# A change to a kernel

A Trainium2 kernel in raw Bass. Each change is traced through the code before it is run; then its result is given, and at the end why.

## The inputs

From the reference program:

~~~python
D_MODEL = 1024
BATCH = 1
SEQ = 256
DEPTH = 1
HEAD_DIM = 64
DIL_PAIRS = ((128, 1), (512, 4), (2048, 16))
DIL_HEADS_PER_GROUP = 4
DIL_HEADS = DIL_HEADS_PER_GROUP * len(DIL_PAIRS)
DIL_WIDTH = DIL_HEADS * HEAD_DIM
DIL_OUT_WIDTH = DIL_HEADS_PER_GROUP * HEAD_DIM
SWA_WINDOW = 128
SWA_Q_HEADS = 8
SWA_KV_HEADS = 2
SWA_Q_WIDTH = SWA_Q_HEADS * HEAD_DIM
SWA_KV_WIDTH = SWA_KV_HEADS * HEAD_DIM
ROPE_THETA = 500000.0
ROPE_DIM = HEAD_DIM // 4
D_FF = 4 * D_MODEL
BLOCK = 128
EPS = 1e-6
NEG = -1e30
IN_SIZES = (DIL_WIDTH, DIL_WIDTH, DIL_WIDTH, SWA_Q_WIDTH, SWA_KV_WIDTH, SWA_KV_WIDTH, D_MODEL, D_MODEL)
IN_WIDTH = sum(IN_SIZES)
DEPTH_2 = 2
MIX_WIDTH = D_MODEL
DIFF_WIDTH = MIX_WIDTH // 2
DIFF_HEADS = DIFF_WIDTH // (2 * HEAD_DIM)
SWA_WIDTH = MIX_WIDTH - DIFF_WIDTH
SWA_Q_HEADS_2 = SWA_WIDTH // HEAD_DIM
SWA_GROUP = SWA_Q_HEADS_2 // SWA_KV_HEADS
WINDOW = 128
D_FF_2 = ((8 * D_MODEL // 3 + 127) // 128) * 128
ROPE_THETA_2 = 10000.0
LN_EPS = 1e-5
def setup_inputs(seed=0):
    out = dict(first_inputs(seed))
    for name, value in second_inputs(seed + 1).items():
        if name != "x":
            out[name + "_2"] = value
    return out
def setup_inputs(seed=0):
    import zlib
    import numpy as np
    out = dict(_drawn_inputs(seed))
    spreads = {}
    factors = {'ln1_g': 8.0,
     'q_norm_a': 8.0,
     'k_norm_a': 8.0,
     'q_norm_b': 8.0,
     'k_norm_b': 8.0,
     'sinks': 64.0,
     'ln2_g': 9.488,
     'diff_lambda_2': 2.891,
     'diff_subln_g_2': 8.0,
     'swa_sink_2': 64.0}
    for name, (base, spread) in spreads.items():
        noise = np.random.default_rng([zlib.crc32(name.encode()), seed]).standard_normal(out[name].shape)
        drawn = base * np.exp(spread * noise) if base else spread * noise
        out[name] = __import__('jax').numpy.asarray(drawn.astype(out[name].dtype))
    for name, factor in factors.items():
        out[name] = (out[name] * factor).astype(out[name].dtype)
    return out
~~~

## The kernel

This version passes the check below. Parts that the changes do not touch are left out, as marked.

~~~python
import math
from contextlib import ExitStack
import numpy as np
import concourse.bass as bass
from concourse import mybir
P = 128
TOK = 256
TT = TOK // P
DM = 1024
KD = DM // P
HD = 64
N1 = 5120
# ... lines 13 to 21 left out
KV = 2
# ... lines 23 to 35 left out
SLOTS = 3
BW = 512
STRIP = (3, 3, 2)
S1 = N1 // BW
S1_GATES = QKV1 // BW
S1_SOLID = 7
STEP_BLOCKS = (1, 1, 1, 1, 1, 1, 1, 1, 1, 1, 2, 2, 2, 2, 2, 2, 2, 0)
NORMS = ((24, 0), (24, 0), (10, QB1), (10, QB1))
MLP_S = FF1 // BW
FFN_H = BW // 2
FFN_S = FF2 // FFN_H
# ... lines 47 to 50 left out
T_MLP = T_WOUT1 + 2
T_LAYER = T_MLP + 2 * MLP_S
L_PROJ = FFN_S
L_WOUT = L_PROJ + S2
L_FFN2 = L_WOUT + 2
L_TRIPLES = L_FFN2 + FFN_S
Y_PARTS = 7
UNITS = 16
# ... lines 59 to 68 left out
def build(nc, x, positions, ln1_g, w_in, q_norm_a, k_norm_a, q_norm_b, k_norm_b, sinks, w_branch_a,
# ... lines 70 to 86 left out
    with ctx:
        def sb(name, shape, dt=F32):
            return ctx.enter_context(nc.sbuf_tensor(name, shape, dt))
        def sem(name):
            return ctx.enter_context(nc.semaphore(name))
        raw = [sb(f"raw{j}", [P, 4, BW]) for j in range(SLOTS)]
        whi = [sb(f"whi{j}", [P, 4, BW], F32R) for j in range(SLOTS)]
        wlo = [sb(f"wlo{j}", [P, 4, BW], F32R) for j in range(SLOTS)]
        xres = sb("xres", [P, TT, DM])
# ... lines 96 to 108 left out
        ident = sb("ident", [P, P])
# ... lines 110 to 125 left out
        rstd = sb("rstd", [P, 24])
        stats = sb("stats", [P, TT, 2, 6])
        mv = sb("mv", [P, TT, 2])
# ... lines 129 to 135 stand in the diff
        sink1 = sb("sink1", [P, 8])
        sink2 = sb("sink2", [P, LAYERS, 8])
        sinkc = sb("sinkc", [P, 8])
# ... lines 139 to 155 left out
        ps = ctx.enter_context(nc.psum_tensor("ps", [P, 8, BW], F32))
        loaded = [sem(f"loaded{j}") for j in range(SLOTS)]
        hi_done = [sem(f"hi_done{j}") for j in range(SLOTS)]
# ... lines 159 to 164 stand in the diff
        g_loaded = sem("g_loaded")
        ident_ready = sem("ident_ready")
        mask_pool = sem("mask_pool")
# ... lines 168 to 188 left out
        top_ready = sem("top_ready")
        e_ready = sem("e_ready")
# ... lines 191 to 224 left out
        def load(sp, slot, t, dst, src, inc=32):
            if not isinstance(t, int) or t > 0:
                sp.wait_ge(lo_done[slot], t)
            sp.dma_start(dst, src).then_inc(loaded[slot], inc)
        def load_strip(sp, t, w, col, width):
            k = 0
            for j, n in enumerate(STRIP):
                load(sp, j, t, raw[j][:, 0:n, 0:width], w[:, k:k + n, ds(col, width)])
                k += n
        def load_ffn_in(sp, t, w, l, s):
            for j in range(2):
                load(sp, j, t, raw[j][:, :, FFN_H:BW], w[l, :, 4 * j:4 * j + 4, ds(s * FFN_H + FF2, FFN_H)], 16)
                sp.dma_start(raw[j][:, :, 0:FFN_H], w[l, :, 4 * j:4 * j + 4, ds(s * FFN_H, FFN_H)]).then_inc(loaded[j], 16)
        def load_ffn_out(sp, t, w, l, s):
            load(sp, 2, t, raw[2][:, :, :].rearrange("p (k h) n -> p k (h n)", h=2), w[l, s, :, :, :])
        def load_down(sp, t, s):
            k = 0
            for j, n in enumerate((2, 1, 1)):
                load(sp, j, t, raw[j][:, 0:2 * n, :].rearrange("p (k h) n -> p k (h n)", h=2),
                     w_down_r[s, :, k:k + n, :])
                k += n
        def load_ln(sp, l, j):
            n = XT1 * (l + 1) + (0, 1, 3)[j]
            sp.wait_ge(xt_src, 4 * n + 4)
            sp.dma_start(ln_g[:, :], ln_g_2[l, j, :].partition_broadcast(P)).then_inc(g_loaded, 16)
# ... lines 250 to 255 stand in the diff
            load_ffn_out(sp, t + 1, wo, l, 1)
            load_ln(sp, l, 2 * f)
            with sp.Fori(3, FFN_S) as s:
                load_ffn_in(sp, t + s, wi, l, s)
                load_ffn_out(sp, t + s - 1, wo, l, s - 1)
        def load_strip2(sp, t, l, j, slots):
            col, width = PROJ2[j]
            for q in slots:
                k = sum(STRIP[:q])
                load(sp, q, t, raw[q][:, 0:STRIP[q], 0:width], w_in2_r[l, :, k:k + STRIP[q], col:col + width])
        block = ctx.enter_context(nc.Block())
        @block.sync
        def _(sp):
            for t in range(TT):
                sp.dma_start(xres[:, t, :], x_r[:, t, :]).then_inc(x_loaded[t], 16)
# ... lines 271 to 274 left out
            load(sp, 0, T_BRANCH, raw[0][:, :, :].rearrange("p (k h) n -> p k (h n)", h=2), wa_r[:, 0:2, :])
# ... lines 276 to 303 left out
            for t in range(TT):
                sp.wait_ge(xt_src, 4 * (XT1 + XT1 * LAYERS) + 2 * t + 2)
                sp.dma_start(out_r[:, t, :], xres[:, t, :]).then_inc(stored, 16)
            sp.wait_ge(stored, 16 * TT)
        def split_hi(act, slot, t, n, width=BW):
# ... lines 309 to 311 left out
            act.activation(whi[slot][:, 0:n, 0:width], raw[slot][:, 0:n, 0:width], ACT.Copy).then_inc(hi_done[slot], 1)
        def split_hi_halves(act, slot, t):
            act.wait_ge(loaded[slot], 32 * (t + 1))
            act.wait_ge(used[slot], t)
            for h in range(2):
                act.activation(whi[slot][:, 2 * h:2 * h + 2, :], raw[slot][:, 2 * h:2 * h + 2, :],
                               ACT.Copy).then_inc(hi_half if h == 0 else hi_done[slot], 1)
        def split_lo_halves(dve, slot, t, part):
            for h in range(2):
                if h == 0:
                    dve.wait_ge(hi_half, part)
                else:
                    dve.wait_ge(hi_done[slot], t + 1)
                dve.tensor_tensor(wlo[slot][:, 2 * h:2 * h + 2, :], raw[slot][:, 2 * h:2 * h + 2, :],
                                  whi[slot][:, 2 * h:2 * h + 2, :].bitcast(F32),
                                  ALU.subtract).then_inc(lo_half if h == 0 else lo_done[slot], 1)
        def split_lo(dve, slot, t, n, width=BW):
            dve.wait_ge(hi_done[slot], t + 1)
            dve.tensor_tensor(wlo[slot][:, 0:n, 0:width], raw[slot][:, 0:n, 0:width],
                              whi[slot][:, 0:n, 0:width].bitcast(F32), ALU.subtract).then_inc(lo_done[slot], 1)
        def split_round(split, eng, t, width=BW, after=(3, 3), after_width=BW):
            split(eng, 2, t, STRIP[2], width)
            split(eng, 0, t + 1, after[0], after_width)
            split(eng, 1, t + 1, after[1], after_width)
        def rsqrt(pool, dst, src, scale, eps, done):
# ... lines 337 to 348 stand in the diff
                    split_lo(pool, 2, T, STRIP[2])
        def rms_pool(pool, i):
            for t in range(TT):
# ... lines 352 to 354 left out
        def _(pool):
# ... lines 356 to 358 left out
            pool.memset(ident[:, :], 0.0)
            pool.drain()
            pool.affine_select(out=ident[:, :], in_=ident[:, :], compare_op=ALU.not_equal, fill=1.0,
# ... lines 362 to 368 left out
            pool.dma_start(sink1[:, :], sinks[0, :].partition_broadcast(P)).then_inc(const_loaded, 16)
# ... lines 370 to 376 left out
            pool.drain()
# ... lines 378 to 384 left out
            pool.drain().then_inc(mask_pool, 1)
# ... lines 386 to 388 left out
            for s in range(S1_GATES, S1):
                pool.wait_ge(proj_out, 2 * s + 2)
                g = gates[:, :, (s - S1_GATES) * BW:(s - S1_GATES + 1) * BW]
                pool.tensor_scalar(g, g, 0.5, 0.5, ALU.mult, ALU.add).then_inc(gate_half, 1)
            rms_pool(pool, 1)
            with pool.Fori(0, LAYERS) as l:
                q = 3 * l
                norm_pool(pool, q, T_LAYER + L_TRIPLES * l + L_PROJ, STRIP[1], True)
                split_lo(pool, 2, T_LAYER + L_TRIPLES * l + L_WOUT, STRIP[2])
                pool.wait_ge(o_out, UNITS * (l + 1) + UNITS // 2)
                pool.tensor_tensor(square[:, 0:TT * BW].rearrange("p (t n) -> p t n", t=TT), heads_out[:, :, 0:BW],
                                   heads_out[:, :, 0:BW], ALU.mult).then_inc(dsq, 1)
                pool.wait_ge(dsum_ready, l + 1)
                pool.tensor_tensor(drs[:, :], dss[:, :], per_head[:, :].to_broadcast([P, TT * 4]), ALU.mult)
                pool.drain()
                pool.tensor_scalar(drs[:, :], drs[:, :], 1.0, EPS2, ALU.mult, ALU.add)
                pool.drain()
                pool.tensor_tensor(drs[:, :], drs[:, :], half[:, 0:TT * 4], ALU.pow)
                for by in range(2):
                    pool.drain()
                    for k in range(TT):
                        v = heads_out[:, k, 0:BW].rearrange("p (h d) -> p h d", d=2 * HD)
                        m = pool.tensor_tensor(v, v, drs[:, 4 * k:4 * k + 4].unsqueeze(2).to_broadcast([P, 4, 2 * HD])
# ... lines 412 to 418 stand in the diff
            for n in STEP_BLOCKS:
                blocks.append(range(at, at + n))
                at += n
# ... lines 422 to 428 stand in the diff
            reads = {ends[3 * s + 2] + 1: S1_SOLID + s for s in range(S1 - S1_SOLID)}
            return blocks, splits, reads
        def xt_act(act, n, tiles=KD, toks=range(TT)):
# ... lines 432 to 438 left out
        def paired(ap, heads):
            return ap.rearrange("p (g r d) -> p r g d", r=KV, d=HD)[:, heads // 4]
        def read_strip(act, done, parts, banks, func=ACT.Copy, scale=1.0):
            act.wait_ge(used[2], done)
            for t in range(TT):
                for col, width, dst in parts:
                    src, d = ps[:, banks[t], col:col + width], dst(t)
                    if len(d.shape) == 3:
                        src = src.rearrange("p (g d) -> p g d", d=HD)
                    m = act.activation(d, src, func, scale=scale)
# ... lines 449 to 463 left out
        def read_proj2(act, t, j):
            col, width = PROJ2[j]
# ... lines 466 to 480 left out
        def width_of(first, u):
            if first and u < UNITS // 2:
                return DIL_G * P * (u % TT + 1)
            if first:
                return KV * P * (u % TT + 1)
            return 2 * TOK
        def exps(act, first, base, u):
            act.wait_ge(top_ready, base + u + 1)
            i = u % 4
            e = ebuf[u % 3]
            if u < UNITS // 2:
                if first:
                    w = width_of(first, u)
                    act.activation(e[:, 0:w], e[:, 0:w], ACT.Exp, bias=ntop[:, i, 0:1],
                                   accum_out=den[:, i, 0:1]).then_inc(e_ready, 1)
                    return
                for r in range(2):
                    o = act.activation(e[:, r * TOK:(r + 1) * TOK], set_of(first, u)[:, r * BW:r * BW + TOK],
                                       ACT.Exp, bias=ntop[:, i, r:r + 1], scale=SCALE, accum_out=den[:, i, r:r + 1])
                o.then_inc(e_ready, 1)
                return
            w = width_of(first, u) // KV
# ... lines 503 to 509 stand in the diff
            if u >= 2:
                act.wait_ge(o_ready, base + u - 1)
            act.activation(ptb[u % 2][:, 0:w], set_of(first, u)[:, 0:w], ACT.Copy).then_inc(pt_out, 1)
        def head_square(act, i):
# ... lines 514 to 516 left out
            act.drain()
            act.activation(square[:, 0:heads * HD], proj[:, i % 2, col:col + heads * HD], ACT.Square).then_inc(head_sq, 1)
        def rms_act(act, i, toks=range(TT)):
            for t in toks:
                if i > 0:
                    act.wait_ge(res_ready, t + 1)
                act.activation(normed[:, t, :], xres[:, t, :], ACT.Square,
                               accum_out=mv[:, t, 1:2]).then_inc(rms_sum, 1)
        def hidden_act(act, g, done, par, ffn, tile0=None, toks=range(TT)):
            w = FFN_H if ffn else BW
            for t in toks:
                if tile0 is not None and t == 0:
                    act.wait_ge(in_tile0, tile0)
                elif tile0 is not None or t == 0:
                    act.wait_ge(used[1 if ffn else 2], done)
                act.activation(hid_a[:, t, 0:w], ps[:, 2 * par + t, 0:w], ACT.Silu if ffn else ACT.Relu).then_inc(hid_act, 1)
# ... lines 533 to 538 left out
        def ffn_act(act, t, g, f, after):
            def step(s, par, n=(4, 4), first=False):
                if not first:
                    hidden_act(act, g + s - 1, t + s, 1 - par, True)
                split_hi(act, 2, t + s - 1, 4)
# ... lines 544 to 550 stand in the diff
            step(1, 1, first=True)
            step(2, 0)
            with act.Fori(3, FFN_S - 2, 2) as s:
                step(s, 1)
                step(s + 1, 0)
            step(FFN_S - 2, 1)
            hidden_act(act, g + FFN_S - 2, t + FFN_S - 1, 1, True)
            split_hi(act, 2, t + FFN_S - 2, 4)
            ht_act(act, g + FFN_S - 2, 1, True)
            split_hi(act, 0, t + FFN_S, after[0])
            split_hi_halves(act, 2, t + FFN_S - 1)
            for i in range(TT):
                hidden_act(act, g + FFN_S - 1, t + FFN_S, 0, True, f + 1, (i,))
                ht_act(act, g + FFN_S - 1, 0, True, (i,))
            split_hi(act, 1, t + FFN_S, after[1])
        def mlp_split(split, eng, t, s, mid, after):
            split(eng, 2, t + 2 * s - 1, 2)
            mid()
            split(eng, 0, t + 2 * s, 4)
            split(eng, 1, t + 2 * s, 2)
# ... lines 571 to 574 left out
        def _(act):
# ... lines 576 to 583 left out
            for s in range(S1_SOLID):
# ... lines 585 to 589 left out
                if s == 2:
# ... lines 591 to 594 left out
                    act.activation(dexp[:, :, :], dsum[:, :, :], ACT.Exp).then_inc(lam_exp, 1)
# ... lines 596 to 599 left out
            read_gate(act, S1_GATES)
            read_qk(act, 0, range(6), 4, QK1_TILES, 4)
            _, splits, reads = gate_plan()
# ... lines 603 to 609 stand in the diff
                if i < UNITS:
                    exps(act, True, 0, i)
                if 1 <= i <= UNITS:
                    read_pt(act, True, 0, i - 1)
                if i < UNITS:
                    for j, s, n in splits.get(i, []):
# ... lines 616 to 622 left out
            split_hi(act, 2, T_WOUT1, STRIP[2])
# ... lines 624 to 626 left out
            split_hi(act, 2, T_WOUT1 + 1, STRIP[2])
# ... lines 628 to 645 left out
            split_hi(act, 2, T_LAYER - 1, 2)
            split_hi(act, 0, T_LAYER, 4)
            xt_act(act, XT1, toks=(0,))
            split_hi(act, 1, T_LAYER, 4)
            with act.Fori(0, LAYERS) as l:
                t, g, n = T_LAYER + L_TRIPLES * l, MLP_S + 2 * FFN_S * l, XT1 * (l + 1)
                xt_act(act, n, toks=(1,))
                ffn_act(act, t, g, 2 * l, STRIP)
                xt_act(act, n + 1, toks=(0,))
                split_hi(act, 2, t + L_PROJ, STRIP[2])
                xt_act(act, n + 1, toks=(1,))
                for j in range(S2):
# ... lines 658 to 664 stand in the diff
                    if j > 0:
                        split_hi(act, 2, t + L_PROJ + j, STRIP[2], PROJ2[j][1])
                    split_hi(act, 0, t + L_PROJ + j + 1, 3, after)
# ... lines 668 to 682 left out
                ffn_act(act, t + L_FFN2, g + FFN_S, 2 * l + 1, (4, 4))
                xt_act(act, n + 4, toks=(0,))
        def xt_dve(dve, n, tiles=KD, toks=range(TT)):
            for t in toks:
                for b in range(2):
# ... lines 688 to 690 left out
                    dve.tensor_tensor(xt_lo[:, ks, tok], ps[:, 2 * t + b, 0:m * P].rearrange("p (k n) -> p k n", k=m),
                                      xt_hi[:, ks, tok].bitcast(F32), ALU.subtract).then_inc(xt_lo_done, 1)
        def maxima(dve, first, base, u):
            if u >= 3:
                dve.wait_ge(pt_ready, base + u - 2)
            dve.wait_ge(s_ready, base + u + 1)
            i = u % 4
# ... lines 698 to 704 stand in the diff
                    n = w // DIL_G
                    dve.tensor_tensor_reduce(e[:, 0:w].rearrange("p (g n) -> p g n", g=DIL_G),
                                             s[:, 0:w].rearrange("p (g n) -> p g n", g=DIL_G),
                                             mask[:, 0:DIL_G, TOK - n:TOK], SCALE, -3e38, ALU.add, ALU.max, top[:, i, 0:1])
                    dve.drain()
                    dve.tensor_scalar(ntop[:, i, 0:1], top[:, i, 0:1], -1.0, None, ALU.mult).then_inc(top_ready, 1)
                    return
                dve.tensor_reduce(top[:, i, :], s.rearrange("p (r n) -> p r n", r=2)[:, :, 0:TOK], AX.X, ALU.max)
                dve.drain()
                dve.tensor_scalar(ntop[:, i, :], top[:, i, :], -SCALE, None, ALU.mult).then_inc(top_ready, 1)
                return
            w = width_of(first, u) // KV
            kind = 3 if first else 4 + u % TT
            for r in range(KV):
# ... lines 719 to 728 stand in the diff
            if first and u < UNITS // 2:
                dve.reciprocal(rden[:, i, 0:1], den[:, i, 0:1])
                return
            if u >= UNITS // 2:
                dve.tensor_tensor(den[:, i, :], den[:, i, :], esink[:, i, :], ALU.add)
                dve.drain()
# ... lines 735 to 737 left out
            dve.drain()
            dve.tensor_tensor(rden[:, i, 1:2], rden[:, i, 1:2], lamc[:, :], ALU.mult)
        def read_out(dve, first, base, u):
            dve.wait_ge(o_ready, base + u + 1)
            o, qt = ps[:, 6 + u % 2, :], u % TT
            if not first and u < UNITS // 2:
                h = u // TT
                dve.tensor_scalar(second[:, :], o[:, 2 * HD:4 * HD], rden[:, u % 4, 1:2], None, ALU.mult)
                dve.drain()
                dve.scalar_tensor_tensor(heads_out[:, qt, h * 2 * HD:(h + 1) * 2 * HD], o[:, 0:2 * HD],
                                         rden[:, u % 4, 0:1], second[:, :], ALU.mult, ALU.subtract).then_inc(o_out, 1)
# ... lines 749 to 763 left out
        def rotate(dve, x1, x2, cos, sin, t1, t2, t3, t4):
# ... lines 765 to 768 left out
            dve.drain()
            dve.tensor_tensor(x1, t1, t2, ALU.subtract)
            return dve.tensor_tensor(x2, t3, t4, ALU.add)
        def norm_heads(dve, i):
# ... lines 773 to 777 left out
            dve.drain()
# ... lines 779 to 784 left out
            dve.drain()
# ... lines 786 to 790 left out
        def rotate_strip(dve, l, j):
            col = PROJ2[j][0]
            heads = 2 if col == SK2 else 8
            dve.drain()
            dve.wait_ge(proj_out, 2 * (S1 + S2 * l + j) + 2)
            for t in range(TT):
# ... lines 797 to 799 left out
                if t > 0:
                    dve.drain()
                m = rotate(dve, v[:, :, 0, :], v[:, :, 1, :], c, s, *tmp)
            m.then_inc(roped, 1)
        def rms_dve(dve, i, toks=range(TT)):
            dve.wait_ge(g_loaded, 16 * (i + 1))
            for t in toks:
                dve.wait_ge(rms_rstd, 2 * i + t + 1)
                dve.scalar_tensor_tensor(normed[:, t, :], xres[:, t, :], lrs[:, t:t + 1], ln_g[:, :],
                                         ALU.mult, ALU.mult).then_inc(xt_src, 2)
        def hidden_dve(dve, g, par, ffn, toks=range(TT)):
            w = FFN_H if ffn else BW
            for t in toks:
                dve.wait_ge(hid_act, 2 * g + t + 1)
                other = ps[:, 2 * par + t, w:2 * w] if ffn else hid_a[:, t, 0:w]
                dve.tensor_tensor(hid_b[:, t, 0:w], hid_a[:, t, 0:w], other, ALU.mult).then_inc(hid_ready, 1)
        def ht_dve(dve, g, par, ffn, toks=range(TT)):
            k = (FFN_H if ffn else BW) // P
            for t in toks:
                tok = slice(t * P, (t + 1) * P)
                dve.wait_ge(ht_hi_done, 2 * g + t + 1)
                dve.tensor_tensor(ht_lo[:, 0:k, tok], ps[:, 2 * par + t, 0:k * P].rearrange("p (k n) -> p k n", k=k),
                                  ht_hi[:, 0:k, tok].bitcast(F32), ALU.subtract).then_inc(ht_lo_done, 1)
        def ffn_dve(dve, t, g, f, after0):
            def step(s, par, n=(4, 4), first=False):
                if not first:
                    hidden_dve(dve, g + s - 1, 1 - par, True)
                split_lo(dve, 2, t + s - 1, 4)
                ht_dve(dve, g + s - 1, 1 - par, True)
                split_lo(dve, 0, t + s + 1, n[0])
                split_lo(dve, 1, t + s + 1, n[1])
            split_lo_halves(dve, 0, t + 1, 2 * f + 1)
            hidden_dve(dve, g, 0, True)
            split_lo(dve, 1, t + 1, 4)
            step(1, 1, first=True)
            step(2, 0)
            with dve.Fori(3, FFN_S - 2, 2) as s:
                step(s, 1)
                step(s + 1, 0)
            step(FFN_S - 2, 1)
            hidden_dve(dve, g + FFN_S - 2, 1, True)
            split_lo(dve, 2, t + FFN_S - 2, 4)
            ht_dve(dve, g + FFN_S - 2, 1, True)
            split_lo(dve, 0, t + FFN_S, after0)
            split_lo_halves(dve, 2, t + FFN_S - 1, 2 * f + 2)
# ... lines 845 to 850 stand in the diff
                if ffn and (t, h) != (1, 1):
                    dve.wait_ge(y_part, parts + 2 * t + h + 1)
                elif t == 0:
# ... lines 854 to 856 left out
                dve.scalar_tensor_tensor(xs, y, (0.5 if ffn else 1.0) / ALPHA, xs, ALU.mult, ALU.add)
            def stat(t, h):
                dve.drain()
                dve.bn_stats(stats[:, t, h, :], xres[:, t, h * BW:(h + 1) * BW])
            def centre(t):
                dve.drain()
                dve.bn_aggr(mv[:, t, :], stats[:, t, :, :].rearrange("p h n -> p (h n)")).then_inc(var_ready, 1)
                dve.drain()
                if t == 0:
                    dve.wait_ge(g_loaded, 32 * (q + 2))
                dve.scalar_tensor_tensor(xres[:, t, :], xres[:, t, :], mv[:, t, 0:1], ln_g[:, :], ALU.subtract, ALU.mult)
            def scale(t):
                dve.drain()
                dve.wait_ge(lrs_ready, 2 * q + t + 1)
                for h in range(2):
                    cols = slice(h * BW, (h + 1) * BW)
                    dve.scalar_tensor_tensor(xres[:, t, cols], xres[:, t, cols], lrs[:, t:t + 1], ln_b[:, cols],
                                             ALU.mult, ALU.add).then_inc(xt_src, 1)
# ... lines 875 to 893 left out
        def angles(dve):
# ... lines 895 to 897 left out
            dve.drain()
# ... lines 899 to 901 left out
            dve.drain()
            dve.tensor_scalar(turns[:, :, :], ang[:, :, :], 1.0 / (2 * math.pi), ROUND, ALU.mult, ALU.add)
            dve.drain()
            dve.tensor_scalar(turns[:, :, :], turns[:, :, :], ROUND, None, ALU.subtract)
            for c in TWO_PI:
                dve.drain()
                dve.scalar_tensor_tensor(ang[:, :, :], turns[:, :, :], -c, ang[:, :, :], ALU.mult, ALU.add)
            dve.drain()
            dve.tensor_scalar(ang[:, :, :], ang[:, :, :], PI_LOW, -PI_LOW, ALU.min, ALU.max)
            dve.drain()
            dve.scalar_tensor_tensor(part[:, :, :], ang[:, :, :], -1.0, ang[:, :, :], ALU.mult, ALU.min)
            dve.drain()
            dve.tensor_scalar(part[:, :, :], part[:, :, :], math.pi / 2, None, ALU.add).then_inc(ang_ready, 1)
        def stride_masks(dve):
            for b, bits in enumerate((3, 15)):
                dve.tensor_scalar(dist4[:, b, :], dist[:, :], bits, None, ALU.bitwise_and)
            dve.drain()
# ... lines 919 to 923 left out
        def lambdas_sums(dve):
            dve.tensor_tensor(dprod[:, :, :, :], dlam[:, :, 0:4:2, :], dlam[:, :, 1:4:2, :], ALU.mult)
            dve.drain()
# ... lines 927 to 933 left out
        def _(dve):
# ... lines 935 to 959 left out
            _, splits, _ = gate_plan()
            dve.wait_ge(mask_pool, 1)
            for i in range(UNITS + 2):
                if i < UNITS:
                    maxima(dve, True, 0, i)
                if 1 <= i <= UNITS:
                    reciprocals(dve, True, 0, i - 1)
                if i >= 2:
# ... lines 968 to 976 stand in the diff
                        split_lo(dve, j, s, n)
            dve.drain().then_inc(xt_src, 4)
            xt_dve(dve, 1, 6)
            split_lo(dve, 1, T_BRANCH, 4)
            split_lo(dve, 2, T_BRANCH, 4)
            dve.wait_ge(gate_half, S1 - S1_GATES)
            dve.wait_ge(used[0], T_BRANCH + 1)
            for t in range(TT):
                dve.tensor_tensor(mixed[:, t, :], ps[:, 2 * t:2 * t + 2, :].rearrange("p b n -> p (b n)"),
                                  gates[:, t, 0:DM], ALU.mult)
            split_lo(dve, 0, T_WOUT1, 3)
            for t in range(TT):
                if t == 0:
                    dve.wait_ge(branch_tile0, 1)
                else:
                    split_lo(dve, 1, T_WOUT1, 3)
                    dve.wait_ge(used[2], T_BRANCH + 1)
                dve.tensor_tensor(mix_b[:, t, :], ps[:, 4 + 2 * t:6 + 2 * t, :].rearrange("p b n -> p (b n)"),
                                  gates[:, t, DM:2 * DM], ALU.mult)
                if t == 1:
                    xt_dve(dve, 2, toks=(0,))
                dve.drain()
# ... lines 999 to 1008 left out
            dve.tensor_tensor(xres[:, 0, BW:DM], xres[:, 0, BW:DM], ps[:, 2, :], ALU.add).then_inc(res_ready, 1)
# ... lines 1010 to 1012 left out
            dve.tensor_tensor(xres[:, 1, BW:DM], xres[:, 1, BW:DM], ps[:, 3, :], ALU.add).then_inc(res_ready, 1)
# ... lines 1014 to 1030 left out
            for t in range(TT):
                if t == 0:
                    dve.wait_ge(y_part, 2)
                else:
                    split_lo(dve, 0, T_LAYER, 4)
                    xt_dve(dve, XT1, toks=(0,))
                    dve.wait_ge(used[2], T_LAYER)
# ... lines 1038 to 1040 left out
            with dve.Fori(0, LAYERS) as l:
# ... lines 1042 to 1057 left out
                for i in range(UNITS + 2):
# ... lines 1059 to 1062 left out
                    if i >= 2:
                        if i == UNITS + 1:
                            dve.drain()
# ... lines 1066 to 1072 left out
                dve.drain().then_inc(xt_src, 4)
                xt_dve(dve, n + 2)
                split_lo(dve, 0, t + L_WOUT + 1, 3)
                split_lo(dve, 1, t + L_WOUT + 1, 3)
                dve.wait_ge(used[2], t + L_WOUT + 1)
                for k in range(TT):
                    xs = xres[:, k, 0:BW]
# ... lines 1080 to 1086 stand in the diff
            for t in range(TT):
                o, tok = ps[:, banks[t], 0:width], slice(t * P, (t + 1) * P)
                pe.matmul(o, hi[:, k, tok], whi[slot][:, b, 0:width], start=start, stop=False)
                pe.matmul(o, hi[:, k, tok], wlo[slot][:, b, 0:width], start=False, stop=False)
                m = pe.matmul(o, lo[:, k, tok], whi[slot][:, b, 0:width], start=False, stop=stop)
            return m
        def tile_mm(pe, hi, lo, k, slot, b, t, bank, start, stop, width=BW):
            o, tok = ps[:, bank, 0:width], slice(t * P, (t + 1) * P)
            pe.matmul(o, hi[:, k, tok], whi[slot][:, b, 0:width], start=start, stop=False)
            pe.matmul(o, hi[:, k, tok], wlo[slot][:, b, 0:width], start=False, stop=False)
            return pe.matmul(o, lo[:, k, tok], whi[slot][:, b, 0:width], start=False, stop=stop)
        def strip_block(pe, t, k, banks, width=BW):
            slot = 0 if k < 3 else 1 if k < 6 else 2
            b = k - sum(STRIP[:slot])
            if b == 0:
                pe.wait_ge(lo_done[slot], t + 1)
            m = block_mm(pe, xt_hi, xt_lo, k, slot, b, banks, k == 0, k == KD - 1, width)
            if b == STRIP[slot] - 1:
                m.then_inc(used[slot], 1)
        def strip(pe, t, banks, width=BW, between=None, at=2):
            for k in range(KD):
                strip_block(pe, t, k, banks, width)
                if between is not None and k == at:
# ... lines 1110 to 1112 left out
        def xt_tile_pe(pe, n, t, src, tiles=KD):
            for b in range(2):
                pe.wait_ge(xt_src, 4 * n + 2 * t + b + 1)
# ... lines 1116 to 1122 stand in the diff
            for t in range(TT):
# ... lines 1124 to 1130 stand in the diff
                        m.then_inc(used[slot], 1)
                    if t == 0 and k == at:
                        xt_tile_pe(pe, n, 1, src)
        def last_strip(pe, T, bank0):
            for t in range(TT):
                for k in range(KD):
                    slot = 0 if k < 3 else 1 if k < 6 else 2
                    b = k - sum(STRIP[:slot])
                    if t == 0 and b == 0:
                        pe.wait_ge(lo_done[slot], T + 1)
                    m = tile_mm(pe, xt_hi, xt_lo, k, slot, b, t, bank0 + t, k == 0, k == KD - 1)
                    if t == 1 and b == STRIP[slot] - 1:
# ... lines 1143 to 1145 left out
        def xt_pe(pe, n, src, tiles=KD):
            for t in range(TT):
                xt_tile_pe(pe, n, t, src, tiles)
            pe.wait_ge(xt_lo_done, 4 * n + 4)
        def qk_pe(pe, base, events, bank0, banks, src, tiles):
# ... lines 1151 to 1185 left out
        def turn_probs(pe, first, base, u):
            pe.wait_ge(e_ready, base + u + 1)
# ... lines 1188 to 1222 left out
        def ffn_in_chunk(pe, t, par, slot, between=None, part=None):
            if part is None:
                pe.wait_ge(lo_done[slot], t + 1)
            for b in range(4):
                if part is not None and b == 0:
                    pe.wait_ge(lo_half, part)
                if part is not None and b == 2:
                    pe.wait_ge(lo_done[slot], t + 1)
# ... lines 1231 to 1236 left out
        def last_in_chunk(pe, t, par, g):
            pe.wait_ge(lo_done[1], t + 1)
# ... lines 1239 to 1244 left out
        def down(pe, t, slots, g, first, last):
            pe.wait_ge(ht_lo_done, 2 * g + 2)
            for slot, ks in slots:
                pe.wait_ge(lo_done[slot], t + 1)
# ... lines 1249 to 1253 left out
        def last_down_ffn(pe, t, g):
            for i in range(TT):
                pe.wait_ge(ht_lo_done, 2 * g + i + 1)
                if i == 0:
                    pe.wait_ge(lo_done[2], t + 1)
# ... lines 1259 to 1267 left out
        def last_down(pe, t, slots, g, par, ffn):
            hid_tile_pe(pe, g, par, 0, ffn)
            for i in range(TT):
                pe.wait_ge(ht_lo_done, 2 * g + i + 1)
                for slot, ks in slots:
                    if i == 0:
                        pe.wait_ge(lo_done[slot], t + 1)
# ... lines 1275 to 1279 left out
                    if i == 1:
                        m.then_inc(used[slot], 1)
                if i == 0:
# ... lines 1283 to 1295 stand in the diff
                step(s, 1)
                step(s + 1, 0)
            step(FFN_S - 2, 1)
            ffn_in_chunk(pe, t + FFN_S - 1, 0, 0, lambda: hid_tr_pe(pe, g + FFN_S - 2, 1, True))
            down(pe, t + FFN_S - 2, FFN_DOWN, g + FFN_S - 2, False, False)
            last_in_chunk(pe, t + FFN_S - 1, 0, g + FFN_S - 1)
            last_down_ffn(pe, t + FFN_S - 1, g + FFN_S - 1)
        @block.tensor
        def _(pe):
            pe.wait_ge(ident_ready, 1)
            first_strip(pe, 0, normed, 0, STRIP)
# ... lines 1307 to 1338 left out
            pe.wait_ge(lo_done[0], T_BRANCH + 1)
# ... lines 1340 to 1343 left out
            for t in range(TT):
                for slot in (1, 2):
                    if t == 0:
                        pe.wait_ge(lo_done[slot], T_BRANCH + 1)
# ... lines 1348 to 1367 left out
            with pe.Fori(0, LAYERS) as l:
# ... lines 1369 to 1376 left out
                for j in range(S2):
                    if j >= 2:
                        pe.wait_ge(proj_out, out0 + 2 * (j - 1))
                    if j == 0:
                        first_strip(pe, n + 1, xres, t + L_PROJ, STRIP, at=6)
                        continue
                    strip(pe, t + L_PROJ + j, pair(j % 2), PROJ2[j][1],
                          between=(lambda: turn(*turns[j])) if j in turns else None, at=5 if j == S2 - 1 else 2)
                pe.wait_ge(qk_out, qk + QK2_BANKS)
                for i in range(UNITS + 2):
# ... lines 1387 to 1390 left out
                    if i < UNITS:
                        scores(pe, False, base, i)
                    if i >= 2:
# ... lines 1394 to 1400 stand in the diff
        'diff_subln_g_2', 'swa_sink_2', 'ffn1_w_in_2', 'ffn1_w_out_2', 'ffn2_w_in_2', 'ffn2_w_out_2', 'ln_g_2',
        'ln_b_2']
def kernel(**inputs):
# ... lines 1404 to 1415 left out
~~~

## The check

Each version is built for the chip and then run in the instruction-level simulator with its race detector on. The run must end, and the outputs must be finite and agree with the reference within bounds. A version can fail by a data race, a semaphore race, a deadlock, NaN or inf, wrong values, a read of memory that it has not written, or a refusal by the build. The simulator fills memory that was never written with NaN and refuses most reads of bytes that still belong to an earlier tile.

## Change 1, to the kernel above

~~~diff
--- before.py
+++ after.py
@@ -129,7 +129,8 @@
         lrs = sb("lrs", [P, TT])
         top = sb("top", [P, 4, 2])
         ntop = sb("ntop", [P, 4, 2])
-        dsink = sb("dsink", [P, 4, 2])
+        nsink = sb("nsink", [P, 4, 2])
+        scratch = sb("scratch", [P, 1])
         esink = sb("esink", [P, 4, 2])
         den = sb("den", [P, 4, 2])
         rden = sb("rden", [P, 4, 2])
@@ -159,6 +160,7 @@
         lo_done = [sem(f"lo_done{j}") for j in range(SLOTS)]
         hi_half = sem("hi_half")
         lo_half = sem("lo_half")
+        lo_first = sem("lo_first")
         used = [sem(f"used{j}") for j in range(SLOTS)]
         x_loaded = [sem(f"x_loaded{t}") for t in range(TT)]
         const_loaded = sem("const_loaded")
@@ -250,6 +252,8 @@
             sp.dma_start(ln_b[:, :], ln_b_2[l, j, :].partition_broadcast(P)).then_inc(g_loaded, 16)
         def load_ffn(sp, t, f, l):
             wi, wo = ffn_in_r[f], ffn_out_r[f]
+            if f == 1:
+                sp.wait_ge(lo_first, l + 1)
             load_ffn_in(sp, t + 1, wi, l, 1)
             load_ffn_out(sp, t, wo, l, 0)
             load_ffn_in(sp, t + 2, wi, l, 2)
@@ -337,12 +341,16 @@
             pool.tensor_scalar(dst, src, scale, eps, ALU.mult, ALU.add)
             pool.drain()
             pool.tensor_tensor(dst, dst, half[:, 0:dst.shape[-1]], ALU.pow).then_inc(done, 1)
-        def norm_pool(pool, q, T, n, last=False):
+        def norm_pool(pool, q, T, n, last=False, mix=None):
             for t in range(TT):
                 pool.wait_ge(var_ready, 2 * q + t + 1)
                 pool.tensor_tensor(lrs[:, t:t + 1], mv[:, t, 1:2], ln_eps[:, :], ALU.add)
                 pool.drain()
                 pool.tensor_tensor(lrs[:, t:t + 1], lrs[:, t:t + 1], half[:, 0:1], ALU.pow).then_inc(lrs_ready, 1)
+                if t == 0 and mix is not None:
+                    pool.wait_ge(hi_done[0], T + 1)
+                    pool.tensor_tensor(wlo[0][:, 2:4, :], raw[0][:, 2:4, :], whi[0][:, 2:4, :].bitcast(F32),
+                                       ALU.subtract).then_inc(lo_done[0], 1)
                 if t == 0:
                     split_lo(pool, 1, T, n)
                 if t == 0 and last:
@@ -412,7 +420,7 @@
                                                if by == 0 else
                                                subgc[:, :].unsqueeze(1).to_broadcast([P, 4, 2 * HD]), ALU.mult)
                 m.then_inc(heads_normed, 1)
-                norm_pool(pool, q + 1, T_LAYER + L_TRIPLES * l + L_FFN2, 4)
+                norm_pool(pool, q + 1, T_LAYER + L_TRIPLES * l + L_FFN2, 4, mix=l)
                 norm_pool(pool, q + 2, T_LAYER + L_TRIPLES * (l + 1), 4)
         def gate_plan():
             blocks, at = [], 0
@@ -422,7 +430,7 @@
             assert at == (S1 - S1_SOLID) * KD
             step_of = {b: i for i, r in enumerate(blocks) for b in r}
             ends = [step_of[s * KD + sum(STRIP[:j + 1]) - 1] for s in range(S1 - S1_SOLID) for j in range(SLOTS)]
-            splits = {0: [(2, S1_SOLID, STRIP[2])]}
+            splits = {2: [(2, S1_SOLID, STRIP[2])]}
             for c in range(3, len(ends) + 3):
                 s, j = S1_SOLID + c // 3, c % 3
                 splits.setdefault(ends[c - 3] + 1, []).append((j, s, STRIP[j] if s < S1 else 4))
@@ -503,7 +511,11 @@
             for r in range(KV):
                 act.activation(e[:, r * w:(r + 1) * w], e[:, r * w:(r + 1) * w], ACT.Exp,
                                bias=ntop[:, i, r:r + 1], accum_out=den[:, i, r:r + 1])
-            act.activation(esink[:, i, :], dsink[:, i, :], ACT.Exp).then_inc(e_ready, 1)
+            g = (u - UNITS // 2) // TT
+            for r in range(KV):
+                o = act.activation(esink[:, i, r:r + 1], (sink1 if first else sinkc)[:, g + 4 * r:g + 4 * r + 1], ACT.Exp,
+                                   bias=ntop[:, i, r:r + 1])
+            o.then_inc(e_ready, 1)
         def read_pt(act, first, base, u):
             w = width_of(first, u)
             act.wait_ge(pt_ready, base + u + 1)
@@ -544,7 +556,7 @@
                 ht_act(act, g + s - 1, 1 - par, True)
                 split_hi(act, 0, t + s + 1, n[0])
                 split_hi(act, 1, t + s + 1, n[1])
-            act.activation(esink[:, 0, :], dsink[:, 0, :], ACT.Silu)
+            act.activation(scratch[:, :], ident[:, 0:1], ACT.Silu)
             split_hi_halves(act, 0, t + 1)
             hidden_act(act, g, t + 1, 0, True)
             split_hi(act, 1, t + 1, 4)
@@ -603,7 +615,7 @@
             for i in range(UNITS + 2):
                 if i in reads:
                     read_gate(act, reads[i])
-                if i == 1:
+                if i == 3:
                     head_square(act, 3)
                 if i == UNITS // 2:
                     read_qk(act, 0, range(6, QK1_BANKS), 6, QK1_TILES, 2)
@@ -658,7 +670,7 @@
                     if j > 0:
                         read_proj2(act, t, j - 1)
                     if j == S2 - 1:
-                        act.activation(esink[:, 0, :], esink[:, 0, :], ACT.Exp)
+                        act.activation(scratch[:, :], ident[:, 0:1], ACT.Exp)
                     if j in (2, 3):
                         read_qk(act, QK1_BANKS + QK2_BANKS * l, (2 * j - 4, 2 * j - 3), 4, QK2_TILES, 3)
                     after = PROJ2[j + 1][1] if j + 1 < S2 else BW
@@ -698,7 +710,7 @@
             e, s = ebuf[u % 3], set_of(first, u)
             g = (u - UNITS // 2) // TT
             if u >= UNITS // 2:
-                dve.tensor_copy(dsink[:, i, :], (sink1 if first else sinkc)[:, g:8:4])
+                dve.tensor_scalar(nsink[:, i, :], (sink1 if first else sinkc)[:, g:8:4], -1.0, None, ALU.mult)
             if u < UNITS // 2:
                 if first:
                     w = width_of(first, u)
@@ -719,10 +731,7 @@
                 dve.tensor_tensor_reduce(e[:, r * w:(r + 1) * w], s[:, r * BW:r * BW + w], mask[:, kind, TOK - w:TOK],
                                          SCALE, -3e38, ALU.add, ALU.max, top[:, i, r:r + 1])
             dve.drain()
-            dve.tensor_tensor(top[:, i, :], top[:, i, :], dsink[:, i, :], ALU.max)
-            dve.drain()
-            dve.tensor_tensor(dsink[:, i, :], dsink[:, i, :], top[:, i, :], ALU.subtract)
-            dve.tensor_scalar(ntop[:, i, :], top[:, i, :], -1.0, None, ALU.mult).then_inc(top_ready, 1)
+            dve.scalar_tensor_tensor(ntop[:, i, :], top[:, i, :], -1.0, nsink[:, i, :], ALU.mult, ALU.min).then_inc(top_ready, 1)
         def reciprocals(dve, first, base, u):
             dve.wait_ge(e_ready, base + u + 1)
             i = u % 4
@@ -845,6 +854,10 @@
             for i in range(TT):
                 hidden_dve(dve, g + FFN_S - 1, 0, True, (i,))
                 ht_dve(dve, g + FFN_S - 1, 0, True, (i,))
+        def split_first(dve, t):
+            dve.wait_ge(hi_done[0], t + 1)
+            dve.tensor_tensor(wlo[0][:, 0:2, :], raw[0][:, 0:2, :], whi[0][:, 0:2, :].bitcast(F32),
+                              ALU.subtract).then_inc(lo_first, 1)
         def norm_dve(dve, q, n, done, ffn, parts, split=None, rest=True):
             def add(t, h):
                 xs, y = xres[:, t, h * BW:(h + 1) * BW], ps[:, (4 + 2 * t + h) if ffn else (2 * h + t), :]
@@ -968,9 +981,9 @@
                     if i == UNITS + 1:
                         dve.drain()
                     read_out(dve, True, 0, i - 2)
-                if i == 2:
+                if i == 3:
                     sum_squares(dve, 3)
-                if i == 3:
+                if i == 5:
                     norm_heads(dve, 3)
                 if i < UNITS:
                     for j, s, n in splits.get(i, []):
@@ -1080,7 +1093,7 @@
                     dve.scalar_tensor_tensor(xs, ps[:, k, :], 1.0 / ALPHA, xs, ALU.mult, ALU.add)
                 split_lo(dve, 2, t + L_WOUT + 1, STRIP[2])
                 norm_dve(dve, q + 1, n + 3, t + L_WOUT + 2, False, 5 + Y_PARTS * l,
-                         split=lambda: split_lo(dve, 0, t + L_FFN2, 4))
+                         split=lambda: split_first(dve, t + L_FFN2))
                 ffn_dve(dve, t + L_FFN2, g + FFN_S, 2 * l + 1, 4)
                 norm_dve(dve, q + 2, n + 4, t + L_TRIPLES, True, 6 + Y_PARTS * l, rest=False)
         def block_mm(pe, hi, lo, k, slot, b, banks, start, stop, width=BW):
@@ -1116,7 +1129,7 @@
                 for i, k in enumerate(range(4 * b, min(4 * b + 4, tiles))):
                     m = pe.transpose(ps[:, 2 * t + b, i * P:(i + 1) * P], src[:, t, k * P:(k + 1) * P], ident[:, :])
                 m.then_inc(xt_tr, 1)
-        def first_strip(pe, n, src, T, chunks, width=BW, at=2, turned=False):
+        def first_strip(pe, n, src, T, chunks, width=BW, at=2, turned=False, mix=None):
             seq = [(slot, b) for slot, blocks in enumerate(chunks) for b in range(blocks)]
             if not turned:
                 xt_tile_pe(pe, n, 0, src)
@@ -1124,7 +1137,9 @@
                 for k, (slot, b) in enumerate(seq):
                     if k % 4 == 0:
                         pe.wait_ge(xt_lo_done, 4 * n + 2 * t + k // 4 + 1)
-                    if t == 0 and b == 0:
+                    if t == 0 and k == 0 and mix is not None:
+                        pe.wait_ge(lo_first, mix + 1)
+                    elif t == 0 and (b == 0 or k == 2 and mix is not None):
                         pe.wait_ge(lo_done[slot], T + 1)
                     m = tile_mm(pe, xt_hi, xt_lo, k, slot, b, t, t, k == 0, k == KD - 1, width)
                     if t == 1 and b == chunks[slot] - 1:
@@ -1283,13 +1298,13 @@
                     m.then_inc(y_part, 1)
         FFN_DOWN = ((2, (0, 1)),)
         MLP_DOWN = ((0, (0, 1)), (1, (2,)), (2, (3,)))
-        def ffn_pe(pe, t, g, f, n, turned):
+        def ffn_pe(pe, t, g, f, n, turned, mix=None):
             def step(s, par, first=False):
                 turn = lambda: hid_tr_pe(pe, g + s - 1, 1 - par, True)
                 ffn_in_chunk(pe, t + s, par, 0, None if first else turn, 2 * f + 1 if first else None)
                 ffn_in_chunk(pe, t + s, par, 1, turn if first else None)
                 down(pe, t + s - 1, FFN_DOWN, g + s - 1, first, False)
-            first_strip(pe, n, xres, t, (4, 4), turned=turned)
+            first_strip(pe, n, xres, t, (4, 4), turned=turned, mix=mix)
             step(1, 1, True)
             step(2, 0)
             with pe.Fori(3, FFN_S - 2, 2) as s:
@@ -1394,7 +1409,7 @@
                         outputs(pe, False, base, i - 2)
                 first_strip(pe, n + 2, heads_out, t + L_WOUT, STRIP)
                 last_strip(pe, t + L_WOUT + 1, 2)
-                ffn_pe(pe, t + L_FFN2, g + FFN_S, 2 * l + 1, n + 3, False)
+                ffn_pe(pe, t + L_FFN2, g + FFN_S, 2 * l + 1, n + 3, False, l)
                 xt_tile_pe(pe, n + 4, 0, xres)
 _INS = ['x', 'positions', 'ln1_g', 'w_in', 'q_norm_a', 'k_norm_a', 'q_norm_b', 'k_norm_b', 'sinks', 'w_branch_a',
         'w_branch_b', 'w_out', 'ln2_g', 'w_up', 'w_down', 'positions_2', 'w_in_2', 'w_out_2', 'diff_lambda_2',
~~~

### Trace

1. The diff, hunk by hunk.
- `dsink` becomes `nsink` `[P,4,2]`, same size; `scratch` `[P,1]` is new.
- Semaphore `lo_first` is new.
- `load_ffn`: with `f == 1`, SP waits `lo_first >= l + 1` first.
- `norm_pool(..., mix)`: at `t == 0`, Pool splits `wlo[0][:, 2:4]` and increments `lo_done[0]`; passed for `q + 1` only.
- `gate_plan`: the first slot 2 split moves from step 0 to step 2.
- `exps`: `esink` comes from two activations on `sink1`/`sinkc` with bias `ntop`.
- The two table-warming activations read `ident` and write `scratch`.
- ACT `head_square(3)` moves from i=1 to i=3; DVE `sum_squares(3)` from 2 to 3; `norm_heads(3)` from 3 to 5.
- `maxima`: `nsink = -sink`, then one `scalar_tensor_tensor` into `ntop`.
- `split_first` on DVE does `wlo[0][:, 0:2]` and increments `lo_first`; it replaces `split_lo` in norm q+1.
- `first_strip`/`ffn_pe` take `mix`; PE waits `lo_first` at k=0 and `lo_done[0]` at k=2.

2. Sink arithmetic. The old code had top = max(top, sink), dsink = sink − top, ntop = −top. The new line `dve.scalar_tensor_tensor(ntop[:, i, :], top[:, i, :], -1.0, nsink[:, i, :], ALU.mult, ALU.min)` gives min(−top, −sink) = −max(top, sink). ACT then gives exp(sink + ntop), the same value with exponent at most 0, so the 64-fold sinks cannot overflow. Columns: for u=8, g=0, the slice `g:8:4` is columns 0 and 4, and `g + 4 * r` is 0, 4; for u=15, g=3, both give 3 and 7. The values agree.

3. DVE read-after-write on `nsink` and `top`. Does the combined operation see both? `nsink` is written at the top of `maxima`, then the two reduces write `top`, then `dve.drain()` stands before the combined operation. The Trainium skill, on the Vector engine, warns that a same-engine read-after-write needs more than program order; the drain supplies it here. The two removed operations took one drain with them, which only separated the removed pair. Both inputs are SBUF tensors starting at partition 0, so the quadrant hazard does not arise.

4. Reuse of `ntop[i]`, i = u % 4. ACT at u now reads `ntop` in two more activations. DVE rewrites the slot at u+4. Before `maxima(u + 4)`, `reciprocals(u + 2)` has waited `e_ready >= base + u + 3`. The increment for u sits on `o`, the r=1 sink activation, the last that `exps` puts on ACT's queue for that unit. So all reads, including r=0, are behind it; ScalarE's queue is strict FIFO. `esink` is consumed by `reciprocals` after the same wait. Closed.

5. ACT now reads `sink1` and `sinkc` directly. Who orders the loads? `sink1` comes from a Pool DMA on `const_loaded`; the DVE read in `maxima` precedes `top_ready`, for which ACT waits, so ACT follows whatever covers the DVE read. The producer of `sinkc` is in left-out lines. It is not in Pool's printed layer loop. If DVE writes it per layer, `maxima(8)` drains before its `top_ready`, ordering the read; the next layer's write follows the previous layer's `reciprocals(15)`, which waits on `e_ready`. Both directions hold on that reading.

6. `scratch` and `ident`. `scratch` is written by ACT alone and read by nobody. `ident` is written by Pool before `ident_ready`; PE waits on it and transposes, and ACT's warm-up follows `xt_act`, which consumes those transposes. Nothing printed rewrites `ident`. The old `esink[:, 0, :]` touches were ACT accesses to a buffer shared with DVE; those are gone. Inputs are 0 and 1, so Silu and Exp are finite.

7. Moved slot 2 split. `STEP_BLOCKS` gives blocks 0 to 9 at steps 0 to 9. For strip 7, ends are steps 2, 5 and 7. The next keys are 3: (0,8), 6: (1,8), 8: (2,8), and the later ones are higher, so key 2 is not overwritten. PE needs slot 2 at block 6, step 6. ACT and DVE split it at i=2, which asks only for scores through about unit 2 and the output of unit 0. `used[2] >= 7` holds after the solid strips. SP's later load of slot 2 waits `lo_done[2] >= 8`, now merely later. No cycle.

8. Moved head norm. ACT at i=3 runs `head_square(3)` before `exps(3)`; DVE at i=3 runs `sum_squares(3)` after `maxima(3)` and `reciprocals(2)`. Neither waits for something behind itself. Pool's power step precedes its gate loop, and `proj_out` comes from ACT without Pool. DVE reaches `norm_heads(3)` at i=5, needing scores of unit 5. Does PE turn those heads before it issues scores 5? The PE lines are left out. ACT reads banks from 6 on at `i == UNITS // 2`, that is 8, into PSUM 6 and 7 that `read_out` also uses as `6 + u % 2`, so the turn belongs near step 8. Three steps of margin are suggested, not shown.

9. Split of slot 0 at T = t + L_FFN2: does `lo_done[0] >= T + 1` still guard everything? It now means only Pool's half. DVE's half is signalled by `lo_first`. Next users of the bytes:
- Reload of `raw[0]`: SP waits `lo_first >= l + 1`, then `load` waits `lo_done[0] >= T + 1`. Both halves are covered.
- ACT's overwrite of `whi[0]` in `split_hi_halves(act, 0, t + 1)`: it waits `loaded[0]` for the reload, which follows both waits.
- PE: (4,4) chunks, t=0: k=0 waits `lo_first`; k=2 waits `lo_done[0]`; k=4 has b=0 and waits `lo_done[1]`. Blocks 0,1 are DVE's and 2,3 Pool's. At t=1, PE already observed all of them.

10. Counts. `lo_first` has one increment per layer, from DVE, and waits are l+1: 1 for l=0, 2 for l=1. `lo_done[0]` still gains one at T, now from Pool. Can it mix with DVE's neighbours? Pool waits `hi_done[0] >= T + 1`; that split needs the load, whose SP wait needed `lo_done[0] >= T`, so DVE's earlier increment landed. DVE's T+1 increment needs the reload, after Pool's. The increments are ordered.

11. Pool's write to `wlo[0][:, 2:4]` against PE's reads for T−1: `hi_done[0] >= T + 1` follows ACT's `used[0] >= T`, as printed in the halves version (the wait lines of `split_hi` are left out). Pool `tensor_tensor` on SBUF with an F32R output has the operand kinds of `split_lo(pool, 1, ...)`; no PSUM is touched, as GpSimd requires.

12. Deadlock through Pool. At t=0 Pool publishes `lrs_ready` before waiting `hi_done[0]`, then waits `hi_done[1]` as before. The ACT order is left out here, but the layer entry splits slot 0 before slot 1. SP's new wait stands where the next load waited for `lo_done[0]` anyway; `load_ffn` is entered after chunk 0 was requested, since it starts at chunk 1. `split_first` waits for the same `hi_done[0]` as its predecessor. No cycle is visible.

13. Space grows by one small tensor and one semaphore; the full total cannot be formed.

14. Weighing. No fault follows from the printed lines. The riskiest new access is the reload of `raw[0]` over DVE's half, closed by `sp.wait_ge(lo_first, l + 1)`. The residual doubt is the unseen PE position of the turned heads in step 8. The forecast is a pass.

Verdict before the run: it passes the check (chance of passing: 85 in 100).

### Result

The version passed the check.

## Why change 1 passed

A near version failed with a data race:

~~~text
RaceCondition: Single-core race (core 0)
WRITE(raw0) without proper synchronization with prior op READ(raw0) which is DVE instruction #649, but this WRITE is only synchronized with DVE instructions through #645. The current op is SDMA packets on HWDGE queue of SP (qSPDynamicHW) engines 0,1,2,3,4,5,6,7,8,9,10,11,12,13,14,15 (#175 on engine 0).
Prior Instruction I-3582 : DVE TensorTensor wait:S[hi_done0]>=R[DVE_tmp_3579] out=[dt.float32r@wlo0_set:[[2048, 128], [1, 1024]]] in=[dt.float32@raw0_set:[[2048, 128], [1, 1024]], dt.float32@whi0_set:[[2048, 128], [1, 1024]]] op=AluOpType.subtract  update:S[lo_first]++1
[cut]
~~~

From that version to this one:

~~~diff
--- before.py
+++ after.py
@@ -253,4 +253,6 @@
         def load_ffn(sp, t, f, l):
             wi, wo = ffn_in_r[f], ffn_out_r[f]
+            if f == 1:
+                sp.wait_ge(lo_first, l + 1)
             load_ffn_in(sp, t + 1, wi, l, 1)
             load_ffn_out(sp, t, wo, l, 0)
~~~

The change splits slot 0's low half for the second FFN between two engines. DVE's `split_first` reads `raw[0][:, 0:2, :]` and increments `lo_first`; Pool reads `raw[0][:, 2:4, :]` and increments `lo_done[0]`. From then on `lo_done[0]` at T + 1 speaks for Pool's half only.

The reload of `raw[0]` waits in `load` on `lo_done[slot]` alone. What keeps it behind DVE's half is the added `if f == 1:` with `sp.wait_ge(lo_first, l + 1)`, placed before `load_ffn_in(sp, t + 1, wi, l, 1)`, the next load of slot 0. PE is held separately by `pe.wait_ge(lo_first, mix + 1)` at k=0.

The near version lacks exactly those two SP lines. Its message names the resulting pair: an SP DMA write of `raw0` against DVE #649, a TensorTensor over 1024 elements (two blocks of 512) that updates `lo_first`; the write was synchronized with DVE only through #645.

The deciding rule is in the code and the message: a semaphore raised by one reader orders nothing about a reader on another engine that the raiser has not waited for, itself or through something that follows that reader, so here the overwriting DMA has to come behind both increments, `lo_done[0]` and `lo_first`.

The trace in hindsight. The forecast was right. Step 9 decided it: it listed the reload of `raw[0]` and named both SP waits, and step 14 ranked that access riskiest; the near run confirms it.

No step that bears on the verdict is false. Step 3 is loose in saying that the removed drain only separated the removed pair: it also stood between the old max into `top` and the old `ntop` operation, which read `top`. Steps 5, 8, 11 and 12 rested partly on left-out lines: the producer of `sinkc`, PE's turn of the moved heads, the waits of `split_hi`, and ACT's split order. The pass settles these for the simulator's check, not for the chip. Step 8's inference about where PE turns the heads was a guess.

To carry over. When one split of a buffer is divided between two engines with separate semaphores, check that every later overwrite of the source, DMA reloads included, waits on both, itself or through something that follows both waits, since the old semaphore now covers only one half.
